# Attention stage: softmax-inverse stores issued from the scalar engine's DMA queue, scale loads issued earlier on the sync queue

A Trainium2 kernel in raw Bass, reviewed for correctness before it was run.

## The reference

~~~python
import math
import jax, jax.numpy as jnp
from jax import lax
import numpy as np
D_MODEL = 1024
BATCH = 1
SEQ = 2048
DEPTH = 1
EPS = 1e-6
GLA_HEADS = 4
GLA_DK = 48
GLA_DV = 96
GLA_QK_WIDTH = GLA_HEADS * GLA_DK
GLA_WIDTH = GLA_HEADS * GLA_DV
GLA_RANK = 16
GLA_GATE_NORM = 16.0
GLA_CHUNK = 64
FOX_HEADS = 6
FOX_DH = 64
FOX_WIDTH = FOX_HEADS * FOX_DH
FOX_BLOCK = 128
MEM_LEN = 256
MEM_HEADS = 4
MEM_DH = 64
MEM_WIDTH = MEM_HEADS * MEM_DH
MIX_WIDTH = GLA_WIDTH + FOX_WIDTH + MEM_WIDTH
IN_SPLITS = (GLA_QK_WIDTH, GLA_QK_WIDTH, GLA_WIDTH, GLA_RANK, GLA_WIDTH,
             FOX_WIDTH, FOX_WIDTH, FOX_WIDTH, FOX_HEADS, FOX_WIDTH,
             MEM_WIDTH, MEM_WIDTH)
IN_COLS = sum(IN_SPLITS)
kernel_name = "hymba_gla_fox_memory_block"
def rmsnorm(x, g):
    xf = x.astype(jnp.float32)
    y = xf * lax.rsqrt(jnp.mean(xf * xf, axis=-1, keepdims=True) + EPS)
    return (y * g.astype(jnp.float32)).astype(x.dtype)
def gla_chunked(q, k, v, log_a):
    B, T, H, K = q.shape
    V = v.shape[-1]
    C = GLA_CHUNK
    N = T // C
    f32 = jnp.float32
    def chunks(a):
        return a.astype(f32).reshape(B, N, C, H, -1).transpose(1, 0, 3, 2, 4)
    qc = chunks(q) * (K ** -0.5)
    kc, vc, gc = chunks(k), chunks(v), chunks(log_a)
    b = jnp.cumsum(gc, axis=3)
    b_last = b[:, :, :, -1:, :]
    q_dec = qc * jnp.exp(b)
    k_dec = kc * jnp.exp(-b)
    k_to_end = kc * jnp.exp(b_last - b)
    causal = jnp.tril(jnp.ones((C, C), f32))
    attn = jnp.einsum('nbhck,nbhsk->nbhcs', q_dec, k_dec) * causal
    o_intra = jnp.einsum('nbhcs,nbhsv->nbhcv', attn, vc)
    kv_chunk = jnp.einsum('nbhsk,nbhsv->nbhkv', k_to_end, vc)
    decay_chunk = jnp.exp(b_last[:, :, :, 0, :])
    def step(S, inp):
        kv_n, dec_n = inp
        return dec_n[..., None] * S + kv_n, S
    _, S_prev = lax.scan(step, jnp.zeros((B, H, K, V), f32), (kv_chunk, decay_chunk))
    o_inter = jnp.einsum('nbhck,nbhkv->nbhcv', q_dec, S_prev)
    o = (o_intra + o_inter).transpose(1, 0, 3, 2, 4).reshape(B, T, H, V)
    return o
def fox_attention(q, k, v, log_f):
    B, T, H, D = q.shape
    nb = T // FOX_BLOCK
    scale = D ** -0.5
    c = jnp.cumsum(log_f.astype(jnp.float32), axis=1).transpose(0, 2, 1)
    kh = k.transpose(0, 2, 1, 3)
    vh = v.transpose(0, 2, 1, 3)
    q_blocks = q.transpose(0, 2, 1, 3).reshape(B, H, nb, FOX_BLOCK, D).transpose(2, 0, 1, 3, 4)
    c_blocks = c.reshape(B, H, nb, FOX_BLOCK).transpose(2, 0, 1, 3)
    starts = jnp.arange(nb, dtype=jnp.int32) * FOX_BLOCK
    key_pos = jnp.arange(T, dtype=jnp.int32)
    def one_block(args):
        qb, cb, start = args
        s = jnp.einsum('bhqd,bhkd->bhqk', qb, kh).astype(jnp.float32) * scale
        s = s + cb[..., :, None] - c[..., None, :]
        q_pos = start + jnp.arange(FOX_BLOCK, dtype=jnp.int32)
        mask = key_pos[None, :] <= q_pos[:, None]
        p = jax.nn.softmax(jnp.where(mask, s, -jnp.inf), axis=-1)
        return jnp.einsum('bhqk,bhkd->bhqd', p.astype(vh.dtype), vh)
    out = lax.map(one_block, (q_blocks, c_blocks, starts))
    return out.transpose(1, 0, 3, 2, 4).reshape(B, T, H * D)
def memory_attention(q, mk, mv):
    B, T, H, D = q.shape
    s = jnp.einsum('bthd,bmhd->bhtm', q, mk).astype(jnp.float32) * (D ** -0.5)
    p = jax.nn.softmax(s, axis=-1)
    o = jnp.einsum('bhtm,bmhd->bthd', p.astype(mv.dtype), mv)
    return o.reshape(B, T, H * D)
def hybrid_layer(x, mem, norm_g, w_in, w_alpha_up, b_alpha, b_forget, gla_norm_g,
                 mem_norm_g, w_mem_kv, w_out):
    B, T, _ = x.shape
    h = rmsnorm(x, norm_g)
    proj = h @ w_in
    idx = [int(i) for i in np.cumsum(IN_SPLITS)[:-1]]
    (g_q, g_k, g_v, g_lr, g_gate, f_q, f_k, f_v, f_fg, f_gate,
     m_q, m_gate) = jnp.split(proj, idx, axis=-1)
    z_alpha = g_lr @ w_alpha_up + b_alpha
    log_a = jax.nn.log_sigmoid(z_alpha.astype(jnp.float32)) / GLA_GATE_NORM
    o_gla = gla_chunked(g_q.reshape(B, T, GLA_HEADS, GLA_DK),
                        g_k.reshape(B, T, GLA_HEADS, GLA_DK),
                        g_v.reshape(B, T, GLA_HEADS, GLA_DV),
                        log_a.reshape(B, T, GLA_HEADS, GLA_DK))
    o_gla = rmsnorm(o_gla, gla_norm_g).reshape(B, T, GLA_WIDTH).astype(x.dtype)
    o_gla = o_gla * jax.nn.silu(g_gate)
    log_f = jax.nn.log_sigmoid((f_fg + b_forget).astype(jnp.float32))
    o_fox = fox_attention(f_q.reshape(B, T, FOX_HEADS, FOX_DH),
                          f_k.reshape(B, T, FOX_HEADS, FOX_DH),
                          f_v.reshape(B, T, FOX_HEADS, FOX_DH), log_f)
    o_fox = o_fox.astype(x.dtype) * jax.nn.silu(f_gate)
    mkv = rmsnorm(mem, mem_norm_g) @ w_mem_kv
    M = mem.shape[1]
    mk, mv = jnp.split(mkv, 2, axis=-1)
    o_mem = memory_attention(m_q.reshape(B, T, MEM_HEADS, MEM_DH),
                             mk.reshape(B, M, MEM_HEADS, MEM_DH),
                             mv.reshape(B, M, MEM_HEADS, MEM_DH))
    o_mem = o_mem.astype(x.dtype) * jax.nn.silu(m_gate)
    mixed = jnp.concatenate([o_gla, o_fox, o_mem], axis=-1)
    return x + mixed @ w_out
def setup_inputs(seed: int = 0) -> dict:
    key = jax.random.key(seed)
    ks = jax.random.split(key, 14)
    f32 = jnp.float32
    nrm = lambda k, s: jax.random.normal(k, s, f32)
    return {
        "x": nrm(ks[0], (BATCH, SEQ, D_MODEL)),
        "mem": nrm(ks[1], (BATCH, MEM_LEN, D_MODEL)),
        "norm_g": 1.0 + 0.02 * nrm(ks[2], (DEPTH, D_MODEL)),
        "w_in": nrm(ks[3], (DEPTH, D_MODEL, IN_COLS)) * D_MODEL ** -0.5,
        "w_alpha_up": nrm(ks[4], (DEPTH, GLA_RANK, GLA_QK_WIDTH)) * GLA_RANK ** -0.5,
        "b_alpha": 0.1 * nrm(ks[5], (DEPTH, GLA_QK_WIDTH)),
        "b_forget": 2.0 + 0.5 * nrm(ks[6], (DEPTH, FOX_HEADS)),
        "gla_norm_g": 1.0 + 0.02 * nrm(ks[7], (DEPTH, GLA_DV)),
        "mem_norm_g": 1.0 + 0.02 * nrm(ks[8], (DEPTH, D_MODEL)),
        "w_mem_kv": nrm(ks[9], (DEPTH, D_MODEL, 2 * MEM_WIDTH)) * D_MODEL ** -0.5,
        "w_out": nrm(ks[10], (DEPTH, MIX_WIDTH, D_MODEL)) * MIX_WIDTH ** -0.5,
        "final_norm_g": 1.0 + 0.02 * nrm(ks[11], (D_MODEL,)),
    }
def reference(x, mem, norm_g, w_in, w_alpha_up, b_alpha, b_forget, gla_norm_g,
              mem_norm_g, w_mem_kv, w_out, final_norm_g):
    h = x
    for layer in range(DEPTH):
        h = hybrid_layer(h, mem, norm_g[layer], w_in[layer], w_alpha_up[layer],
                         b_alpha[layer], b_forget[layer], gla_norm_g[layer],
                         mem_norm_g[layer], w_mem_kv[layer], w_out[layer])
    return rmsnorm(h, final_norm_g)
_drawn_inputs = setup_inputs
def setup_inputs(seed=0):
    import zlib
    import numpy as np
    out = dict(_drawn_inputs(seed))
    spreads = {}
    factors = {'norm_g': 3.728,
     'b_alpha': 3.483,
     'gla_norm_g': 8.0,
     'mem_norm_g': 8.0,
     'final_norm_g': 2.829}
    for name, (base, spread) in spreads.items():
        noise = np.random.default_rng([zlib.crc32(name.encode()), seed]).standard_normal(out[name].shape)
        drawn = base * np.exp(spread * noise) if base else spread * noise
        out[name] = __import__('jax').numpy.asarray(drawn.astype(out[name].dtype))
    for name, factor in factors.items():
        out[name] = (out[name] * factor).astype(out[name].dtype)
    return out
~~~

## The kernel before

This version passed the check below.

Parts that the change does not touch are left out, as marked.

~~~python
import concourse.bass as bass
from concourse import mybir
from contextlib import ExitStack
F32 = mybir.dt.float32
F32R = mybir.dt.float32r
BF16 = mybir.dt.bfloat16
ALU = mybir.AluOpType
ACT = mybir.ActivationFunctionType
AX = mybir.AxisListType
P = 128
D = 1024
T = 2048
M = 256
KT = D // P
TT = T // P
EPS = 1e-6
CH = 512
NCH = T // CH
GLA_H, GLA_DK, GLA_DV, GLA_R, GLA_C, GLA_GATE = 4, 48, 96, 16, 64, 16.0
FOX_H, DH = 6, 64
MEM_H = 4
MIX_T = 8
TOK_C = FOX_H * DH + FOX_H + GLA_R
FGLR = FOX_H + GLA_R
NSPLIT, NGATE, NRAW = 8, 8, 6
NCOL = NSPLIT + NGATE + NRAW
IN = [192, 192, 384, 16, 384, 384, 384, 384, 6, 384, 256, 256]
OFF = [sum(IN[:i]) for i in range(len(IN) + 1)]
G_Q, G_K, G_V, G_LR, G_GATE, F_Q, F_K, F_V, F_FG, F_GATE, M_Q, M_GATE = OFF[:-1]
HI, LO = 0, 1
PASSES = [(HI, HI), (HI, LO), (LO, HI)]
class Scratch:
    def __init__(self, nc):
        def dram(name, shape, dt):
            return nc.dram_tensor(name, shape, dt).ap()
# ... lines 36 to 46 left out
class Pools:
# ... lines 48 to 55 left out
    def sb(self, name, shape, dt=F32, side="left"):
        return self.ctx.enter_context(self.nc.sbuf_tensor(f"{self.tag}_{name}", shape, dt, side=side))
    def ps(self, name, shape, dt=F32):
        return self.ctx.enter_context(self.nc.psum_tensor(f"{self.tag}_{name}", shape, dt))
    def sem(self, name):
        if self.cleared is None:
            return self.ctx.enter_context(self.nc.semaphore(f"{self.tag}_{name}"))
        sem = self.nc.alloc_semaphore(f"{self.tag}_{name}")
        self.cleared.append(sem)
        return sem
class Constants:
    MADE = 9
# ... lines 68 to 91 left out
def memory_keys_values(nc, scr, consts, tokens, mem, mem_norm_g, w_mem_kv):
    ident = consts.ident
    MT = M // P
    KV = 2 * MEM_H * DH
    QUARTERS = 4
    QK = KT // QUARTERS
# ... lines 98 to 241 left out
class TokenStage:
    RAW = 4
# ... lines 244 to 322 left out
def project_tokens(nc, scr, tk, hT, fglr, w_cols):
    V = FOX_H * DH
# ... lines 325 to 437 left out
class ColumnUnits:
    KINDS = ["raw"] * NRAW + ["gate"] * 3 + ["split"] * NSPLIT + ["gate"] * (NGATE - 3)
    FIRST_SPLIT = NRAW + 3
    UNITS = NCOL * NCH
    G0 = 36
    STEPS = T // P
# ... lines 444 to 456 left out
def columns_and_linear_attention(nc, scr, ident, gla_mask, tk, hT, fglr, w_cols, b_forget, w_alpha_up, b_alpha,
                                 gla_norm_g):
    CU = ColumnUnits
    R = 8
    NS = CU.STEPS
    HB = 64
    KR = HB + GLA_DK
    W2 = 2 * GLA_DV
    GV = GLA_H * GLA_DV
    RING = 4
    PAIRS = 2
    QKW = GLA_H * GLA_DK
    Z_UNITS = {10 + 2 * g: g for g in range(NCH)}
    LR_UNIT, CLEAR_UNIT = 7, 24
    gs = 1.0 / GLA_GATE
    ctx = ExitStack()
    with ctx:
# ... lines 474 to 504 left out
        S = [[k.sb(f"S{r}{p}", [KR, W2]) for p in range(PAIRS)] for r in range(RING)]
# ... lines 506 to 528 left out
        IN_DMAS = 16 * 5
        CLEARS = 4 + 1 + RING * PAIRS
        raw = scr.raw.rearrange("(j p) t -> j p t", p=P)
        with nc.Block() as block:
            @block.sync
            def _(sp):
# ... lines 535 to 568 left out
                def store_unit(u):
# ... lines 570 to 576 left out
                    else:
                        for i in (HI, LO):
                            sp.dma_start(scr.split[j - CU.FIRST_SPLIT, i, :, cols], stage[s][i][:, :]).then_inc(stored[s], 16)
                sp.wait_ge(pads, 2 * PAIRS)
                for p in range(PAIRS):
# ... lines 582 to 627 left out
            def _(pe):
                def decay_logits(g):
# ... lines 630 to 634 left out
                    for p in range(PAIRS):
                        nc.tensor.matmul(kvps[p][0:KR, :], wup[p][:, :], lr[:, g * CH:(g + 1) * CH], start=True, stop=True
                                         ).then_inc(z_done, 1)
                def key_side(n):
# ... lines 639 to 647 left out
                    for p in range(PAIRS):
                        mm = nc.tensor.matmul(aps[:, p * 2 * P:(p + 1) * 2 * P], kd[:, p, :],
                                              qpad[:, p, :, :].rearrange("r e t -> r (e t)"), start=True, stop=True)
                    mm.then_inc(attn_done, 1)
                def value_side(n):
# ... lines 653 to 658 left out
                def outputs(n):
# ... lines 660 to 662 left out
                    for p in range(PAIRS):
                        o = ops[:, p * W2:(p + 1) * W2]
                        for e in range(2):
# ... lines 666 to 668 left out
                            nc.tensor.matmul(o[GLA_C * e:GLA_C * (e + 1), :],
                                             qd[n % 2][:, p, GLA_C * e:GLA_C * (e + 1)], S[m % RING][p][:, :],
                                             start=True, stop=False, skip_group_check=True)
                        for e in range(2):
                            h = 2 * p + e
                            mm = nc.tensor.matmul(o[:, e * GLA_DV:(e + 1) * GLA_DV], am[:, h * P:(h + 1) * P],
                                                  vt[:, h * GLA_DV:(h + 1) * GLA_DV],
                                                  start=False, stop=True, skip_group_check=True)
                    mm.then_inc(o_done, 1)
                def chunk_states(n):
# ... lines 679 to 682 left out
                    for p in range(PAIRS):
                        for e in range(2):
                            rows = slice(GLA_C * e, GLA_C * (e + 1))
                            mm = nc.tensor.matmul(kvps[e][0:KR, p * W2:(p + 1) * W2], kt[rows, p * KR:(p + 1) * KR],
                                                  vt[rows, p * W2:(p + 1) * W2], start=True, stop=True)
                    mm.then_inc(kv_done, 1)
                def transposed_outputs(n):
# ... lines 690 to 700 left out
                for u in range(CU.UNITS):
# ... lines 702 to 704 left out
                    n, half_step = CU.step_at(u)
                    if n is not None:
                        if half_step == 0:
                            if n >= 1:
# ... lines 709 to 728 left out
            def _(act):
# ... lines 730 to 768 left out
                def evacuate(u):
                    j, c = divmod(u, NCH)
                    s = u % 2
                    if CU.KINDS[j] == "split":
                        act.wait_ge(projected, u + 1)
                        act.wait_ge(stored[s], CU.sent_before(u))
                        nc.scalar.activation(stage[s][HI][:, :].bitcast(F32R), cps[s][:, :], ACT.Copy).then_inc(hi_done, 1)
                    elif CU.KINDS[j] == "gate":
                        act.wait_ge(projected, u + 1)
                        act.wait_ge(stored[s], CU.sent_before(u))
# ... lines 779 to 789 left out
                for u in range(CU.UNITS):
                    if u in Z_UNITS:
                        softplus(Z_UNITS[u])
                    n, half_step = CU.step_at(u)
                    if n is not None:
                        if half_step == 0:
                            if 0 <= n < NS:
                                copy_values(n)
                                copy_keys(n)
                            if n >= 1:
                                squares(n - 1)
                        elif 0 <= n + 1 < NS:
                            exponentials(n + 1)
                    evacuate(u)
            @block.vector
            def _(dve):
# ... lines 806 to 887 left out
                def evacuate(u):
                    j, c = divmod(u, NCH)
                    s = u % 2
                    if CU.KINDS[j] == "split":
                        dve.wait_ge(hi_done, u - NCH * CU.FIRST_SPLIT + 1)
                        if c == 0:
                            dve.wait_ge(evacuated, u)
                        nc.vector.tensor_tensor(stage[s][LO][:, :].bitcast(F32R), cps[s][:, :], stage[s][HI][:, :],
                                                ALU.subtract).then_inc(evacuated, 1)
                    elif CU.KINDS[j] == "raw":
                        dve.wait_ge(projected, u + 1)
                        if u >= 2:
                            dve.wait_ge(stored[s], CU.sent_before(u))
                        nc.vector.tensor_copy(stage[s][HI][:, :], cps[s][:, :]).then_inc(evacuated, 1)
                def forget_sums():
# ... lines 903 to 906 left out
                    dve.wait_ge(dve_rows, 3)
                    nc.vector.tensor_tensor_scan(f, f, a, 0.0, ALU.add, ALU.max).then_inc(dve_rows, 1)
                dve.wait_ge(rows_copied, 1)
                dve.wait_ge(bias_loaded, 16)
                nc.vector.tensor_scalar(f, f, bf[:, 0:1], None, ALU.add).then_inc(dve_rows, 1)
                for u in range(CU.UNITS):
# ... lines 913 to 916 left out
                    n, half_step = CU.step_at(u)
                    if n is not None:
                        if half_step == 0:
                            if 0 <= n < NS:
# ... lines 921 to 934 left out
            def _(pool):
                def split(j):
                    s = j % 2
                    pool.wait_ge(cols_loaded[s], 16 * (j // 2 + 1))
# ... lines 939 to 1007 left out
                def split_mix(n):
# ... lines 1009 to 1014 left out
                    nc.gpsimd.tensor_tensor(mst[n % 2][LO][:, :, :], mx[:, :, :], mst[n % 2][HI][:, :, :].bitcast(F32),
                                            ALU.subtract).then_inc(mix_lo, 1)
                split(0)
                pool.dma_start(bf[:, :], b_forget.rearrange("a h -> h a")).then_inc(bias_loaded, 16)
                split(1)
                for p in range(PAIRS):
                    pool.memset(wup[p][:, :], 0.0).then_inc(pads, 1)
# ... lines 1022 to 1025 left out
                for u in range(CU.UNITS):
                    j, c = divmod(u, NCH)
                    if c == 0 and j >= 1 and j + 1 < NCOL:
                        split(j + 1)
                    if u == CLEAR_UNIT:
                        clear_tiles()
                    n, half_step = CU.step_at(u)
                    if n is not None:
                        if half_step == 0:
                            if n >= 1:
# ... lines 1036 to 1043 left out
class Ring:
    def __init__(self, it, per):
        self.it, self.per = it, per
    def at(self, n):
        return self.it * self.per + n
class FirstHead:
    def __init__(self, nc, ctx, scr, fox, e=0):
        self.scr, self.fox, self.e = scr, fox, e
        k = Pools(nc, ctx, f"{'fox' if fox else 'att'}{e}")
        W = T if fox else M
# ... lines 1054 to 1056 left out
        self.v = k.sb("v", [P, W // P, 2 * DH], F32R)
        self.zeroed, self.filled = k.sem("zeroed"), k.sem("filled")
        self.pieces = 1 if e else NCH
        self.loaded = [k.sem(f"loaded{g}") for g in range(self.pieces)]
    FILLS = property(lambda self: 2 if self.fox else 1)
    def loads_of(self, g):
# ... lines 1063 to 1079 left out
    def load_v(self, sp, r, g):
        head, v, scr = bass.ds(2 * r + self.e, 1), self.v, self.scr
        if self.fox:
            n = TT // self.pieces
            blocks = slice(n * g, n * (g + 1))
            self.send(sp, g, v[:, blocks, :], scr.fox_v[head, :, blocks, :].rearrange("a p b c -> (a p) b c"))
        elif g == 0:
            self.send(sp, g, v[:, :, :], scr.mem_v[head].rearrange("a p b c -> (a p) b c"))
    def load_qk(self, sp, r, g):
# ... lines 1089 to 1094 left out
        def part(tile, i):
            return scr.split[bass.ds(tile, 1), i, rows, cols].rearrange("a p t -> (a p) t")
        loads = [(qa[top, cols], part(qt, HI)), (qa[bottom, cols], part(qt, LO))]
        if fox:
            head = bass.ds(2 * r + e, 1)
            loads += [(ka[top, cols], part(r + 5, LO)), (ka[bottom, cols], part(r + 5, HI)),
                      (qb[top, cols], part(qt, HI)), (kb[top, cols], part(r + 5, HI)),
                      (qb[DH + 2:DH + 4, cols], scr.crow[0:2, head, cols].rearrange("i a t -> (i a) t")),
                      (kb[DH:DH + 2, cols], scr.crow[2:4, head, cols].rearrange("i a t -> (i a) t"))]
        elif g == 0:
            def key(i):
                return scr.mem_k[bass.ds(r, 1), i, rows, :].rearrange("a p t -> (a p) t")
# ... lines 1107 to 1109 left out
def softmax_attention(nc, scr, ident, ident_b, mask, first, opening, next_stages):
    fox = first.fox
    tag = "fox" if fox else "att"
    W = T if fox else M
    NB = W // P
    NG = T // CH
    ROUNDS = (FOX_H if fox else MEM_H) // 2
    SCALE = DH ** -0.5
    QT = CH // P
    PT = 4
    DEPTH = PT - 1 if fox else PT - 3
    AUX = DH
# ... lines 1122 to 1124 left out
                for c in range(g + 1):
                    yield hd, g, i, c, CH if c < g else P * (i + 1)
            else:
                yield hd, g, i, 0, W
    def key_units(hd, g):
        for j in range(4 * (g + 1) if fox else NB):
            yield hd, g, j, max(0, j - 4 * g) if fox else 0
    turns = [(0, g) for g in range(NG)] + [(1, g) for g in reversed(range(NG))]
    keys_of = lambda g: CH * (g + 1) if fox else W
    ctx = ExitStack()
    with ctx:
        k = Pools(nc, ctx, tag)
        second = FirstHead(nc, ctx, scr, fox, e=1)
        heads = (first, second)
        qa, qb, ka, kb, v = ([getter(x) for x in heads] for getter in (
            lambda x: x.qa, lambda x: x.qb, lambda x: x.ka, lambda x: x.kb, lambda x: x.v))
        prob = [k.sb(f"prob{b}", [P, QT, W]) for b in range(2)]
        pT = [[k.sb(f"pT{b}{i}", [P, CH], F32R) for i in (HI, LO)] for b in range(PT)]
        nmax = [k.sb(f"nmax{b}", [P, CH // P, 4]) for b in range(2)]
        nm = [k.sb(f"nm{b}", [P, CH // P]) for b in range(2)]
        rsum = [k.sb(f"rsum{b}", [P, CH // P]) for b in range(2)]
        rinv = [k.sb(f"rinv{b}", [P, CH // P]) for b in range(2)]
        gate = [k.sb(f"gate{b}", [DH, CH]) for b in range(2)]
        low = k.sb("low", [DH, CH])
        scale = [k.sb(f"scale{b}", [DH, CH]) for b in range(2)]
        o = [k.sb(f"o{b}", [DH, CH]) for b in range(2)]
        om = [[k.sb(f"om{b}{i}", [DH, CH], F32R) for i in (HI, LO)] for b in range(2)]
        sps = [k.ps(f"sps{b}", [P, CH]) for b in range(2)]
        TPS = 4
        tps = [k.ps(f"tps{b}", [P, CH]) for b in range(TPS)]
        ops = [k.ps(f"ops{b}", [P, CH]) for b in range(2)]
        names = ("pool_goes gate_scaled gate_loaded0 gate_loaded1 scored negated maxed expd transposed pt_hi pt_lo "
                 "weighed inverted inv_stored low_done added scale_loaded0 scale_loaded1 gated o_hi o_lo stored0 stored1 "
                 "sp_goes").split()
        (pool_goes, gate_scaled, gate_loaded0, gate_loaded1, scored, negated, maxed, expd, transposed, pt_hi, pt_lo,
         weighed, inverted, inv_stored, low_done, added, scale_loaded0, scale_loaded1, gated, o_hi, o_lo, stored0,
         stored1, sp_goes) = map(k.sem, names)
        gate_loaded, stored, scale_loaded = (gate_loaded0, gate_loaded1), (stored0, stored1), (scale_loaded0, scale_loaded1)
        n_scores = sum(len(list(score_units(*t))) for t in turns)
        n_keys = sum(len(list(key_units(*t))) for t in turns)
        n_turns = len(turns)
        def at_turn(t):
            return (sum(len(list(score_units(*x))) for x in turns[:t]),
                    sum(len(list(key_units(*x))) for x in turns[:t]))
        def plan(t, last):
            units = list(key_units(*turns[t]))
            ahead = [] if last and t + 1 == n_turns else list(score_units(*turns[(t + 1) % n_turns]))
            done, tiles, out = 0, 0, []
            for m in range(len(units)):
                upto = min(len(ahead), -(-len(ahead) * (m + 1) * (4 if fox else 3) // (3 * len(units))))
                ready = (done if fox and m + 1 < len(units) else upto) * QT // len(ahead) if ahead else 0
                out.append((units[m], list(range(done, upto)), list(range(tiles, ready))))
                done, tiles = upto, ready
            return ahead, out
        def ends(t, m):
            return t >= 1 and m == (3 if fox else 1)
        def rounds(eng, round_):
            with eng.Fori(0, ROUNDS - 1) as r:
                round_(r, False)
            round_(ROUNDS - 1, True)
        with nc.Block() as block:
            @block.sync
            def _(sp):
                def load_gate(r, t):
                    e, g = turns[t]
                    src = scr.gates[bass.ds(r + (3 if fox else 6), 1), DH * e:DH * (e + 1), g * CH:(g + 1) * CH]
                    sp.dma_start(gate[t % 2][:, :], src.rearrange("a p t -> (a p) t")).then_inc(gate_loaded[t % 2], 16)
                for head in opening[:1]:
                    head.first_loads(sp)
                load_gate(0, 0)
                load_gate(0, 1)
                second.first_loads(sp)
                for head in opening[1:]:
                    head.first_loads(sp)
                for stage in next_stages:
                    stage.first_loads(sp)
                def store_inverses(r, t):
                    b = t % 2
                    sp.wait_ge(inverted, r * n_turns + t + 1)
                    sp.wait_ge(gate_scaled, r * n_turns + max(t - 1, 0))
                    sp.sem_inc(sp_goes, 1)
                    sp.dma_start(scr.inv[b].rearrange("(i p) -> p i", p=P), rinv[b][:, :],
                                 allow_slow_non_contiguous=True).then_inc(inv_stored, 16)
                def load_scale(r, t):
                    b = t % 2
                    sp.wait_ge(inv_stored, 16 * (r * n_turns + t + 1))
                    sp.sem_inc(sp_goes, 1)
                    sp.dma_start(scale[b][:, :], scr.inv[b].partition_broadcast(DH)).then_inc(scale_loaded[b], 16)
                def round_(r, last):
                    for t, (e, g) in enumerate(turns):
                        if t + 1 < n_turns:
                            store_inverses(r, t + 1)
                        elif not last:
                            store_inverses(r + 1, 0)
                        sp.wait_ge(o_lo, r * n_turns + t + 1)
                        sp.sem_inc(sp_goes, 1)
                        for i in (HI, LO):
                            dst = scr.mix[i, 4 * g:4 * g + 4, DH * e:DH * (e + 1), bass.ds(r + (3 if fox else 6), 1), :]
                            sp.dma_start(dst.rearrange("a p b t -> p a (b t)"),
                                         om[t % 2][i][:, :].rearrange("p (a t) -> p a t", t=P).bitcast(F32)
                                         ).then_inc(stored[t % 2], 16)
                        if t + 1 < n_turns:
                            load_scale(r, t + 1)
                        elif not last:
                            load_scale(r + 1, 0)
                        if t + 2 < n_turns:
                            load_gate(r, t + 2)
                        elif not last:
                            load_gate(r + 1, t + 2 - n_turns)
                        if not last and t + 2 in (n_turns // 2, n_turns):
                            sp.wait_ge(scored, r * n_scores + at_turn(t + 2)[0])
                            sp.sem_inc(sp_goes, 1)
                            for piece in range(heads[e].pieces):
                                heads[e].load_qk(sp, r + 1, piece)
                        if not last and t + 1 in (n_turns // 2, n_turns):
                            for piece in range(heads[e].pieces):
                                heads[e].load_v(sp, r + 1, piece)
                store_inverses(0, 0)
                load_scale(0, 0)
                rounds(sp, round_)
                for b in range(2):
                    sp.wait_ge(stored[b], 16 * ROUNDS * n_turns)
            @block.tensor
            def _(pe):
                def round_(r, last, prologue=False):
                    S, K, G, E = Ring(r, n_scores), Ring(r, n_keys), Ring(r, n_turns), Ring(r, QT * n_turns)
                    def scores(u, n):
                        e, g, i, c, w = u
                        if i == 0 and c == 0 and e == 0:
                            pe.wait_ge(first.loaded[g], (r + 1 + n // n_scores) * 16 * first.loads_of(g))
                        if n == n_scores // 2:
                            pe.wait_ge(second.loaded[0], (r + 1) * 16 * second.loads_of(0))
                        if n >= 2:
                            pe.wait_ge(negated, S.at(n - 1))
                        qcols = slice((4 * g + i) * P, (4 * g + i + 1) * P)
                        wide = max(w, 2 * P)
                        kcols = slice(c * CH, c * CH + wide)
                        diagonal = fox and c == g
                        nc.tensor.matmul(sps[n % 2][:, 0:wide], qa[e][:, qcols], ka[e][:, kcols],
                                         start=True, stop=False)
                        if diagonal:
                            nc.tensor.matmul(sps[n % 2][:, w - P:w], ident_b[:, :], mask[:, :],
                                             start=False, stop=False, skip_group_check=True)
                        mm = nc.tensor.matmul(sps[n % 2][:, 0:wide], qb[e][:, qcols], kb[e][:, kcols],
                                              start=False, stop=True)
                        mm.then_inc(scored, 1)
                    def transposes(u, n, t, q0):
                        e, g, j, i0 = u
                        pe.wait_ge(pt_lo, K.at(max(n - TPS + 1, 0)))
                        for i in range(i0, QT):
                            if q0:
                                pe.wait_ge(expd, E.at(QT * t + i + 1))
                            mm = nc.tensor.transpose(tps[n % TPS][:, i * P:(i + 1) * P],
                                                     prob[t % 2][:, i, j * P:(j + 1) * P], ident[:, :])
                        mm.then_inc(transposed, 1)
                    def weigh(u, n, t, first, last):
                        e, g, j, i0 = u
                        if first:
                            pe.wait_ge(added, G.at(max(t - 1, 0)))
                        for i in (HI, LO):
                            if i == HI:
                                pe.wait_ge(pt_hi, K.at(n + 1))
                            else:
                                pe.wait_ge(pt_lo, K.at(n + 1))
                            mm = nc.tensor.matmul(ops[t % 2][:, i0 * P:CH], v[e][:, j, :], pT[n % PT][i][:, i0 * P:CH],
                                                  start=(first and i == HI), stop=(last and i == LO),
                                                  skip_group_check=True)
                        mm.then_inc(weighed, 1)
                    if prologue:
# ... lines 1294 to 1296 left out
                    waiting = []
                    for t in range(n_turns):
                        k0, s1 = at_turn(t)[1], at_turn(t + 1)[0]
                        ahead, steps = plan(t, last)
                        for m, (u, made, _) in enumerate(steps):
                            transposes(u, k0 + m, t, m == 0)
                            for a in made:
                                scores(ahead[a], s1 + a)
                            waiting.append((u, k0 + m, t, m == 0, m == len(steps) - 1))
                            if len(waiting) > DEPTH:
                                weigh(*waiting.pop(0))
                    for x in waiting:
                        weigh(*x)
                round_(0, False, prologue=True)
                rounds(pe, round_)
            @block.scalar
            def _(act):
                def round_(r, last, prologue=False):
                    K, G, E = Ring(r, n_keys), Ring(r, n_turns), Ring(r, QT * n_turns)
                    def exponentials(t, i):
                        w = keys_of(turns[t % n_turns][1]) - (CH - P * (i + 1) if fox else 0)
                        act.wait_ge(maxed, E.at(QT * t + i + 1))
                        nc.scalar.activation(prob[t % 2][:, i, 0:w], prob[t % 2][:, i, 0:w], ACT.Exp,
                                             bias=nm[t % 2][:, i:i + 1], scale=-1.0,
                                             accum_out=rsum[t % 2][:, i:i + 1]).then_inc(expd, 1)
                    def pt_high(u, n):
                        e, g, j, i0 = u
                        act.wait_ge(transposed, K.at(n + 1))
                        act.wait_ge(weighed, K.at(max(n - PT + 1, 0)))
                        nc.scalar.activation(pT[n % PT][HI][:, i0 * P:CH], tps[n % TPS][:, i0 * P:CH], ACT.Copy
                                             ).then_inc(pt_hi, 1)
                    def low_half(t):
                        act.wait_ge(weighed, K.at(at_turn(t + 1)[1]))
                        act.wait_ge(added, G.at(t))
                        nc.scalar.activation(low[:, :], ops[t % 2][DH:P, :], ACT.Copy).then_inc(low_done, 1)
                    if prologue:
                        for i in range(QT):
                            exponentials(0, i)
                        return
                    for t in range(n_turns):
                        k0 = at_turn(t)[1]
                        for m, (u, _, tiles) in enumerate(plan(t, last)[1]):
                            pt_high(u, k0 + m)
                            for i in tiles:
                                exponentials(t + 1, i)
                            if ends(t, m):
                                low_half(t - 1)
                    low_half(n_turns - 1)
                round_(0, False, prologue=True)
                rounds(act, round_)
            @block.vector
            def _(dve):
                def round_(r, last, prologue=False):
                    S, K, G, E = Ring(r, n_scores), Ring(r, n_keys), Ring(r, n_turns), Ring(r, QT * n_turns)
                    def negate(u, n, t):
                        e, g, i, c, w = u
                        dve.wait_ge(scored, S.at(n + 1))
                        if t >= 1 and i == 0 and c == 0:
                            dve.wait_ge(transposed, K.at(at_turn(t - 1)[1]))
                        nc.vector.tensor_scalar(prob[t % 2][:, i, c * CH:c * CH + w], sps[n % 2][:, 0:w], -SCALE, None,
                                                ALU.mult, ALU.min, accum_out=nmax[t % 2][:, i, c:c + 1]
                                                ).then_inc(negated, 1)
                        if c == (g if fox else 0):
                            dve.wait_ge(negated, S.at(n + 1))
                            nc.vector.tensor_reduce(nm[t % 2][:, i:i + 1], nmax[t % 2][:, i, 0:c + 1], AX.X, ALU.min
                                                    ).then_inc(maxed, 1)
                    def pt_low(u, n):
                        e, g, j, i0 = u
                        dve.wait_ge(pt_hi, K.at(n + 1))
                        nc.vector.tensor_tensor(pT[n % PT][LO][:, i0 * P:CH], tps[n % TPS][:, i0 * P:CH],
                                                pT[n % PT][HI][:, i0 * P:CH].bitcast(F32), ALU.subtract
                                                ).then_inc(pt_lo, 1)
                    def invert(t):
                        dve.wait_ge(expd, E.at(QT * (t + 1)))
                        dve.wait_ge(inv_stored, 16 * G.at(max(t - 1, 0)))
                        nc.vector.reciprocal(rinv[t % 2][:, :], rsum[t % 2][:, :]).then_inc(inverted, 1)
                    def add(t):
                        dve.wait_ge(low_done, G.at(t + 1))
                        dve.wait_ge(o_lo, G.at(max(t - 1, 0)))
                        nc.vector.tensor_tensor(o[t % 2][:, :], ops[t % 2][0:DH, :], low[:, :], ALU.add
                                                ).then_inc(added, 1)
                    if prologue:
                        for n, u in enumerate(score_units(*turns[0])):
                            negate(u, n, 0)
                        return
                    for t in range(n_turns):
                        k0, s1 = at_turn(t)[1], at_turn(t + 1)[0]
                        ahead, steps = plan(t, last)
                        invert(t)
                        for m, (u, made, _) in enumerate(steps):
# ... lines 1387 to 1389 left out
                            if ends(t, m):
                                add(t - 1)
                    add(n_turns - 1)
                for head in opening:
                    head.first_fill(nc.vector)
                round_(0, False, prologue=True)
                rounds(dve, round_)
            @block.gpsimd
            def _(pool):
                second.first_fill(pool)
                pool.wait_ge(second.filled, second.FILLS)
                def round_(r, last):
                    G = Ring(r, n_turns)
                    def gated_output(t):
                        b = t % 2
                        pool.wait_ge(gate_loaded[b], 16 * (r * (n_turns // 2) + t // 2 + 1))
                        pool.wait_ge(scale_loaded[b], 16 * (r * (n_turns // 2) + t // 2 + 1))
                        nc.gpsimd.tensor_tensor(gate[b][:, :], scale[b][:, :], gate[b][:, :], ALU.mult
                                                ).then_inc(gate_scaled, 1)
                        pool.wait_ge(gate_scaled, G.at(t + 1))
                        pool.wait_ge(added, G.at(t + 1))
                        nc.gpsimd.tensor_tensor(o[b][:, :], o[b][:, :], gate[b][:, :], ALU.mult).then_inc(gated, 1)
                        pool.wait_ge(gated, G.at(t + 1))
                        pool.wait_ge(stored[b], 32 * (r * (n_turns // 2) + t // 2))
                        pool.sem_inc(pool_goes, 1)
                        nc.gpsimd.tensor_scalar(om[b][HI][:, :], o[b][:, :], 1.0, 1.0, ALU.mult, ALU.mult).then_inc(o_hi, 1)
                        pool.wait_ge(o_hi, G.at(t + 1))
                        nc.gpsimd.tensor_tensor(om[b][LO][:, :], o[b][:, :], om[b][HI][:, :].bitcast(F32),
                                                ALU.subtract).then_inc(o_lo, 1)
                    for t in range(n_turns):
                        for m, (u, _, _) in enumerate(plan(t, last)[1]):
                            if ends(t, m):
                                gated_output(t - 1)
                    gated_output(n_turns - 1)
                rounds(pool, round_)
class OutWeights:
    RAW = 3
    def __init__(self, nc, ctx, w_out, final_norm_g):
# ... lines 1428 to 1430 left out
        self.raw = [k.sb(f"raw{s}", [P, D]) for s in range(self.RAW)]
        self.loaded, self.g_loaded = [k.sem(f"loaded{s}") for s in range(self.RAW)], k.sem("g_loaded")
    def load(self, sp, kk):
        sp.dma_start(self.raw[kk % self.RAW][:, :], self.w_out[0, kk * P:(kk + 1) * P, :]
# ... lines 1435 to 1440 left out
def project_out(nc, scr, out, x, weights):
    x_t = x[0].rearrange("(t p) d -> t p d", p=P)
    out_t = out[0].rearrange("(t p) d -> t p d", p=P)
    NC = D // CH
    RAW, w_raw, g = weights.RAW, weights.raw, weights.g
    ctx = ExitStack()
    with ctx:
# ... lines 1448 to 1454 left out
        names = ("w_hi w_lo mix_loaded0 mix_loaded1 x_loaded0 x_loaded1 projected added "
                 "squared mean_done filled rstd_done normed stored0 stored1 sp_goes").split()
        (w_hi, w_lo, mix_loaded0, mix_loaded1, x_loaded0, x_loaded1, projected, added,
         squared, mean_done, filled, rstd_done, normed, stored0, stored1, sp_goes) = map(k.sem, names)
        w_loaded, mix_loaded = weights.loaded, (mix_loaded0, mix_loaded1)
        x_loaded, stored = (x_loaded0, x_loaded1), (stored0, stored1)
        with nc.Block() as block:
            @block.sync
            def _(sp):
# ... lines 1464 to 1475 left out
                with sp.Fori(1, TT // 2) as h:
                    for s in range(2):
                        t = 2 * h + s
                        sp.wait_ge(projected, t - 1)
                        sp.sem_inc(sp_goes, 1)
                        sp.wait_ge(added, t - 1)
                        sp.sem_inc(sp_goes, 1)
                        load(t, s)
            @block.tensor
            def _(pe):
                def tile(h, s, first):
                    t = 2 * h + s
                    pe.wait_ge(mix_loaded[s], 32 * (h + 1))
                    if not first:
                        pe.wait_ge(added, t - 1)
                    for kk in range(MIX_T):
# ... lines 1492 to 1499 left out
                for s in range(2):
                    tile(0, s, True)
                with pe.Fori(1, TT // 2) as h:
                    for s in range(2):
# ... lines 1504 to 1548 left out
def hymba_block(nc, out, x, mem, norm_g, w_cols, w_tok, w_alpha_up, b_alpha, b_forget, gla_norm_g, mem_norm_g,
# ... lines 1550 to 1552 left out
    with ctx:
# ... lines 1554 to 1567 left out
        weights_out = OutWeights(nc, ctx, w_out, final_norm_g)
        fox_head, att_ctx = FirstHead(nc, ctx, scr, fox=True), ExitStack()
        with att_ctx:
            att_head = FirstHead(nc, att_ctx, scr, fox=False)
# ... lines 1572 to 1574 left out
_OUTS = [((1, T, D), "float32")]
# ... lines 1576 to 1588 left out
def kernel(**inputs):
# ... lines 1590 to 1594 left out
    for name, a in laid_out(inputs).items():
        arrays[f"in_{name}"] = a
        args[name] = nc.dram_tensor(f"in_{name}", a.shape, mybir.dt.from_np(a.dtype), kind="ExternalInput").ap()
    shape, dtype = _OUTS[0]
    out = nc.dram_tensor("out_0", shape, mybir.dt.from_np(np.dtype(dtype)), kind="ExternalOutput").ap()
# ... lines 1600 to 1603 left out
~~~

## The change

Each turn's reciprocal row sums travel from `rinv` through the DRAM scratch `scr.inv` and return broadcast into `scale`. The change takes the store off the sync engine, where it queued behind other waits, and issues it from the scalar engine just after the first `pt_high` of the turn. The sync engine then only issues the broadcast load, now before it waits for the turn's output, so the scale should arrive sooner. Reuse of the buffers stays guarded by `inverted`, `gate_scaled` and `inv_stored`.

~~~diff
--- before.py
+++ after.py
@@ -1154,12 +1154,12 @@
         tps = [k.ps(f"tps{b}", [P, CH]) for b in range(TPS)]
         ops = [k.ps(f"ops{b}", [P, CH]) for b in range(2)]
         names = ("pool_goes gate_scaled gate_loaded0 gate_loaded1 scored negated maxed expd transposed pt_hi pt_lo "
                  "weighed inverted inv_stored low_done added scale_loaded0 scale_loaded1 gated o_hi o_lo stored0 stored1 "
-                 "sp_goes").split()
+                 "sp_goes act_goes").split()
         (pool_goes, gate_scaled, gate_loaded0, gate_loaded1, scored, negated, maxed, expd, transposed, pt_hi, pt_lo,
          weighed, inverted, inv_stored, low_done, added, scale_loaded0, scale_loaded1, gated, o_hi, o_lo, stored0,
-         stored1, sp_goes) = map(k.sem, names)
+         stored1, sp_goes, act_goes) = map(k.sem, names)
         gate_loaded, stored, scale_loaded = (gate_loaded0, gate_loaded1), (stored0, stored1), (scale_loaded0, scale_loaded1)
         n_scores = sum(len(list(score_units(*t))) for t in turns)
         n_keys = sum(len(list(key_units(*t))) for t in turns)
         n_turns = len(turns)
@@ -1197,37 +1197,27 @@
                 for head in opening[1:]:
                     head.first_loads(sp)
                 for stage in next_stages:
                     stage.first_loads(sp)
-                def store_inverses(r, t):
-                    b = t % 2
-                    sp.wait_ge(inverted, r * n_turns + t + 1)
-                    sp.wait_ge(gate_scaled, r * n_turns + max(t - 1, 0))
-                    sp.sem_inc(sp_goes, 1)
-                    sp.dma_start(scr.inv[b].rearrange("(i p) -> p i", p=P), rinv[b][:, :],
-                                 allow_slow_non_contiguous=True).then_inc(inv_stored, 16)
                 def load_scale(r, t):
                     b = t % 2
                     sp.wait_ge(inv_stored, 16 * (r * n_turns + t + 1))
+                    sp.wait_ge(gate_scaled, r * n_turns + max(t - 1, 0))
                     sp.sem_inc(sp_goes, 1)
                     sp.dma_start(scale[b][:, :], scr.inv[b].partition_broadcast(DH)).then_inc(scale_loaded[b], 16)
                 def round_(r, last):
                     for t, (e, g) in enumerate(turns):
                         if t + 1 < n_turns:
-                            store_inverses(r, t + 1)
+                            load_scale(r, t + 1)
                         elif not last:
-                            store_inverses(r + 1, 0)
+                            load_scale(r + 1, 0)
                         sp.wait_ge(o_lo, r * n_turns + t + 1)
                         sp.sem_inc(sp_goes, 1)
                         for i in (HI, LO):
                             dst = scr.mix[i, 4 * g:4 * g + 4, DH * e:DH * (e + 1), bass.ds(r + (3 if fox else 6), 1), :]
                             sp.dma_start(dst.rearrange("a p b t -> p a (b t)"),
                                          om[t % 2][i][:, :].rearrange("p (a t) -> p a t", t=P).bitcast(F32)
                                          ).then_inc(stored[t % 2], 16)
-                        if t + 1 < n_turns:
-                            load_scale(r, t + 1)
-                        elif not last:
-                            load_scale(r + 1, 0)
                         if t + 2 < n_turns:
                             load_gate(r, t + 2)
                         elif not last:
                             load_gate(r + 1, t + 2 - n_turns)
@@ -1238,9 +1228,8 @@
                                 heads[e].load_qk(sp, r + 1, piece)
                         if not last and t + 1 in (n_turns // 2, n_turns):
                             for piece in range(heads[e].pieces):
                                 heads[e].load_v(sp, r + 1, piece)
-                store_inverses(0, 0)
                 load_scale(0, 0)
                 rounds(sp, round_)
                 for b in range(2):
                     sp.wait_ge(stored[b], 16 * ROUNDS * n_turns)
@@ -1328,16 +1317,25 @@
                     def low_half(t):
                         act.wait_ge(weighed, K.at(at_turn(t + 1)[1]))
                         act.wait_ge(added, G.at(t))
                         nc.scalar.activation(low[:, :], ops[t % 2][DH:P, :], ACT.Copy).then_inc(low_done, 1)
+                    def store_inverses(t):
+                        b = t % 2
+                        act.wait_ge(inverted, G.at(t + 1))
+                        act.wait_ge(gate_scaled, G.at(max(t - 1, 0)))
+                        act.sem_inc(act_goes, 1)
+                        act.dma_start(scr.inv[b].rearrange("(i p) -> p i", p=P), rinv[b][:, :],
+                                      allow_slow_non_contiguous=True).then_inc(inv_stored, 16)
                     if prologue:
                         for i in range(QT):
                             exponentials(0, i)
                         return
                     for t in range(n_turns):
                         k0 = at_turn(t)[1]
                         for m, (u, _, tiles) in enumerate(plan(t, last)[1]):
                             pt_high(u, k0 + m)
+                            if m == 0:
+                                store_inverses(t)
                             for i in tiles:
                                 exponentials(t + 1, i)
                             if ends(t, m):
                                 low_half(t - 1)
~~~

## The check

The check is the build for the chip, then a run in the instruction-level simulator with its race detector on. The run must end, and the outputs must be finite and agree with the reference within bounds. The ways it can end:

A. it passes
B. a data race: two accesses to the same memory (SBUF, PSUM or DRAM) that nothing orders, a PSUM bank conflict among them
C. a semaphore race: a wait that different increments can meet, or an increment or clear that is not ordered with a wait and can change what the wait sees
D. deadlock or hang: instructions wait on each other for ever, whether the build finds the cycle, the simulator stops, or the run times out
E. NaN or inf turns up in an output or on the way
F. wrong values: finite, but they differ from the reference by more than the check allows
G. a read of memory that was never written or still holds another tile's data, or an access out of bounds
H. the build refuses the kernel: no space, an operand or instruction that the hardware rules do not allow, or a check of the builder such as low-precision accumulation
I. the chip stops the program with an error

## The review, before the run

Notation: turn t of a round, b = t % 2, counts relative to the round.

**`scr.inv[b]` (DRAM).** Store t overwrites what load t-2 read. `act.wait_ge(gate_scaled, G.at(max(t - 1, 0)))` means Pool has scaled turn t-2, so that load has landed. Safe.

**`scale[b]`.** Load t overwrites what Pool read in turn t-2. The new `sp.wait_ge(gate_scaled, r * n_turns + max(t - 1, 0))` covers it. `scale_loaded` is split by parity, so each copy has at most one load in flight. Safe.

**`rinv[b]`.** The store reads it after `inverted` reaches t+1. DVE rewrites it two turns later behind `dve.wait_ge(inv_stored, 16 * G.at(max(t - 1, 0)))`. This is safe only if `inv_stored` counts stores in order.

**Counts.** ACT issues one store per turn, 8 per round, none in the prologue. Loads are one at the start plus one per turn except the final one, so thresholds and totals agree. `act_goes` is never waited on, like `sp_goes`.

**Deadlock.**
- ACT at turn t needs `inverted` t+1. DVE's `invert(t)` needs exponentials that ACT issued in turn t-1.
- ACT also needs turn t-2 scaled, which needs load t-2. SP issues that at the start of its turn t-3, after store t-2 from ACT turn t-2.
- At a round boundary SP waits in `load_scale(r + 1, 0)` for ACT's first store of round r+1. The path to that store uses the first head's operands, already reloaded in SP turns 2 and 3. It also needs the last turn scaled, whose scale and gate loads were issued in SP turns 6 and 5.
- The second head's `v` reload comes after this wait, and the next scores to need it are in PE turn 3 of the new round. No cycle found.

**`inv_stored`: least trusted.** It is one semaphore shared by every store. Previously SP ran store t, then `load_scale(t)` with `sp.wait_ge(inv_stored, 16 * (r * n_turns + t + 1))`, then store t+1. Only one store could be outstanding. Now ACT issues the stores and never waits on `inv_stored`.

Check whether another chain proves store 0 finished before store 1 is issued in round 0:
- `inverted >= 2` comes from `invert(1)`, which waits for `inv_stored >= 16 * 0`.
- `gate_scaled >= G.at(0)` is 0 and proves nothing.
- ACT's own order passes through exponentials, `pt_high` and `low_half(0)`. The last needs `weighed` and `added >= 0`. Neither depends on scale or store 0.
- DVE's `add(0)` waits for `o_lo >= 0`. PE's first weigh of turn 1 waits for `added >= 0`.

Nothing orders them. In general, store t is guaranteed only that store t-2 landed, because `gate_scaled >= t - 1` reaches back through load t-2. Stores t-1 and t can therefore both be outstanding on one counter.

SP's wait for 16 in `load_scale(0, 0)` can then be met by store 1's increment, or by a mix of both, with store 0 incomplete. The load could read `scr.inv[0]` too early. `invert(2)` waits for the same 16 before overwriting `rinv[0]`, so it has the same ambiguity.

The Trainium skill's page on DMA says DMAs from one issuing engine do not complete in FIFO order, and asks for one semaphore per in-flight slot. Using the ACT queue for both stores closes nothing. Three other streams here are split by parity (`gate_loaded0/1`, `scale_loaded0/1`, `stored0/1`). `inv_stored` did without only because SP serialised it.

A turn of compute will usually outlast the small store, so values would probably be right. A detector that follows ordering rather than timing should still object.

**Other.** Shapes, dtypes and the arithmetic are unchanged. An ACT-issued plain copy is legal, and one more semaphore per stage is a small cost.

A 21%, B 7%, C 62%, D 4%, E 0.5%, F 1.5%, G 1%, H 2%, I 1%.

Forecast: C.

## The result

The version failed with a semaphore race.

~~~text
SemaphoreRace: DVE (I-7549) waits for semaphore $197 att_inv_stored >= 16, which can be met by Activation (I-7144) (incremented it to 16) and also by Activation (I-7162) (incremented it to 32): on hardware the wait may pass after either.
~~~

## The repair

A later version passed the same check. Against the failing version:

~~~diff
--- before.py
+++ after.py
@@ -1148,24 +1148,25 @@
         low = k.sb("low", [DH, CH])
         scale = [k.sb(f"scale{b}", [DH, CH]) for b in range(2)]
         o = [k.sb(f"o{b}", [DH, CH]) for b in range(2)]
         om = [[k.sb(f"om{b}{i}", [DH, CH], F32R) for i in (HI, LO)] for b in range(2)]
         sps = [k.ps(f"sps{b}", [P, CH]) for b in range(2)]
         TPS = 4
         tps = [k.ps(f"tps{b}", [P, CH]) for b in range(TPS)]
         ops = [k.ps(f"ops{b}", [P, CH]) for b in range(2)]
         names = ("pool_goes gate_scaled gate_loaded0 gate_loaded1 scored negated maxed expd transposed pt_hi pt_lo "
-                 "weighed inverted inv_stored low_done added scale_loaded0 scale_loaded1 gated o_hi o_lo stored0 stored1 "
+                 "weighed inverted inv_stored0 inv_stored1 low_done added scale_loaded0 scale_loaded1 gated o_hi o_lo stored0 stored1 "
                  "sp_goes act_goes").split()
         (pool_goes, gate_scaled, gate_loaded0, gate_loaded1, scored, negated, maxed, expd, transposed, pt_hi, pt_lo,
-         weighed, inverted, inv_stored, low_done, added, scale_loaded0, scale_loaded1, gated, o_hi, o_lo, stored0,
+         weighed, inverted, inv_stored0, inv_stored1, low_done, added, scale_loaded0, scale_loaded1, gated, o_hi, o_lo, stored0,
          stored1, sp_goes, act_goes) = map(k.sem, names)
-        gate_loaded, stored, scale_loaded = (gate_loaded0, gate_loaded1), (stored0, stored1), (scale_loaded0, scale_loaded1)
+        gate_loaded, stored = (gate_loaded0, gate_loaded1), (stored0, stored1)
+        scale_loaded, inv_stored = (scale_loaded0, scale_loaded1), (inv_stored0, inv_stored1)
         n_scores = sum(len(list(score_units(*t))) for t in turns)
         n_keys = sum(len(list(key_units(*t))) for t in turns)
         n_turns = len(turns)
         def at_turn(t):
             return (sum(len(list(score_units(*x))) for x in turns[:t]),
                     sum(len(list(key_units(*x))) for x in turns[:t]))
         def plan(t, last):
             units = list(key_units(*turns[t]))
             ahead = [] if last and t + 1 == n_turns else list(score_units(*turns[(t + 1) % n_turns]))
@@ -1194,19 +1195,19 @@
                 load_gate(0, 0)
                 load_gate(0, 1)
                 second.first_loads(sp)
                 for head in opening[1:]:
                     head.first_loads(sp)
                 for stage in next_stages:
                     stage.first_loads(sp)
                 def load_scale(r, t):
                     b = t % 2
-                    sp.wait_ge(inv_stored, 16 * (r * n_turns + t + 1))
+                    sp.wait_ge(inv_stored[b], 16 * (r * (n_turns // 2) + t // 2 + 1))
                     sp.wait_ge(gate_scaled, r * n_turns + max(t - 1, 0))
                     sp.sem_inc(sp_goes, 1)
                     sp.dma_start(scale[b][:, :], scr.inv[b].partition_broadcast(DH)).then_inc(scale_loaded[b], 16)
                 def round_(r, last):
                     for t, (e, g) in enumerate(turns):
                         if t + 1 < n_turns:
                             load_scale(r, t + 1)
                         elif not last:
                             load_scale(r + 1, 0)
@@ -1318,19 +1319,19 @@
                         act.wait_ge(weighed, K.at(at_turn(t + 1)[1]))
                         act.wait_ge(added, G.at(t))
                         nc.scalar.activation(low[:, :], ops[t % 2][DH:P, :], ACT.Copy).then_inc(low_done, 1)
                     def store_inverses(t):
                         b = t % 2
                         act.wait_ge(inverted, G.at(t + 1))
                         act.wait_ge(gate_scaled, G.at(max(t - 1, 0)))
                         act.sem_inc(act_goes, 1)
                         act.dma_start(scr.inv[b].rearrange("(i p) -> p i", p=P), rinv[b][:, :],
-                                      allow_slow_non_contiguous=True).then_inc(inv_stored, 16)
+                                      allow_slow_non_contiguous=True).then_inc(inv_stored[b], 16)
                     if prologue:
                         for i in range(QT):
                             exponentials(0, i)
                         return
                     for t in range(n_turns):
                         k0 = at_turn(t)[1]
                         for m, (u, _, tiles) in enumerate(plan(t, last)[1]):
                             pt_high(u, k0 + m)
                             if m == 0:
@@ -1360,19 +1361,19 @@
                                                     ).then_inc(maxed, 1)
                     def pt_low(u, n):
                         e, g, j, i0 = u
                         dve.wait_ge(pt_hi, K.at(n + 1))
                         nc.vector.tensor_tensor(pT[n % PT][LO][:, i0 * P:CH], tps[n % TPS][:, i0 * P:CH],
                                                 pT[n % PT][HI][:, i0 * P:CH].bitcast(F32), ALU.subtract
                                                 ).then_inc(pt_lo, 1)
                     def invert(t):
                         dve.wait_ge(expd, E.at(QT * (t + 1)))
-                        dve.wait_ge(inv_stored, 16 * G.at(max(t - 1, 0)))
+                        dve.wait_ge(inv_stored[t % 2], 16 * (r * (n_turns // 2) + t // 2))
                         nc.vector.reciprocal(rinv[t % 2][:, :], rsum[t % 2][:, :]).then_inc(inverted, 1)
                     def add(t):
                         dve.wait_ge(low_done, G.at(t + 1))
                         dve.wait_ge(o_lo, G.at(max(t - 1, 0)))
                         nc.vector.tensor_tensor(o[t % 2][:, :], ops[t % 2][0:DH, :], low[:, :], ALU.add
                                                 ).then_inc(added, 1)
                     if prologue:
                         for n, u in enumerate(score_units(*turns[0])):
                             negate(u, n, 0)
~~~

## Why

**The fault.** Every reciprocal store adds 16 to one counter: `.then_inc(inv_stored, 16)`. The change moved these stores from the sync engine to the scalar engine, out from behind the wait that had kept them one at a time.

Before the change, SP issued store t, then `load_scale` with `sp.wait_ge(inv_stored, 16 * (r * n_turns + t + 1))`, and only afterwards store t+1. At most one store was ever outstanding, so a total of 16 meant that store 0 had landed. After the change, ACT issues the stores and never waits on `inv_stored`. SP's wait remains, but it no longer precedes the next store in any engine's program.

**The message.** The waiter is `dve.wait_ge(inv_stored, 16 * G.at(max(t - 1, 0)))` in `invert`. With 8 turns per round, the threshold is 0 for t = 0 and t = 1 of round 0, 16 for t = 2, and at least 32 in every later turn. The named wait is therefore `invert(2)` of round 0, in the stage tagged `att`. At 16 per store, the increments to 16 and 32 are the first two stores, t = 0 and t = 1.

Nothing makes store 1 wait for store 0:
- Its wait `act.wait_ge(inverted, G.at(t + 1))` needs `invert(1)`, whose own threshold on `inv_stored` is 0.
- Its wait on `gate_scaled` is for `G.at(0)`, also 0 in round 0.

By the time `invert(2)` reaches its wait, both stores have been issued. It first waits for all exponentials of turn 2. ACT issues those in its turn 1, after `store_inverses(1)` at `m == 0`. Sixteen of the thirty-two counts can then come from either store, as the message says, or on hardware from a mix of the two.

The wait protects `rinv[0]`, which store 0 reads and `invert(2)` overwrites. SP's `load_scale(0, 0)` waits for the same 16 before reading `scr.inv[0]`, and has the same weakness.

**The repair.** It splits the counter by buffer parity. The store line becomes `.then_inc(inv_stored[b], 16)`. Both waits are rewritten to count only stores of their own parity: `16 * (r * (n_turns // 2) + t // 2 + 1)` for the load and `16 * (r * (n_turns // 2) + t // 2)` for `invert`.

Now `invert(2)` waits for 16 on `inv_stored[0]`, and store 1 increments `inv_stored[1]`. The next store on `inv_stored[0]` is store 2. It needs `inverted >= 3`, which `invert(2)` itself produces after its wait, so it cannot meet that wait early. For the load, store t+2 waits for `gate_scaled` to reach t+1, so turn t has been scaled and `load_scale(t)` has already passed. Each counter has at most one store outstanding.

This is a cure: each threshold now proves that the particular store has landed. The edits to `names`, the unpacking and the regrouped tuples only carry the new semaphores. `act_goes`, the `gate_scaled` waits and the earlier place of `load_scale` stay as they were in the failing version, so they did not cause this message.

**Not settled.** The message names one wait, so it does not show whether SP's wait would also be reported. Nor does it show what the `fox` stage would give, though both come from the same function. Making ACT wait for the previous store before issuing the next should also remove the ambiguity; that is not run.

## On a chip

It could do harm: the Trainium skill's DMA page says stores from one issuing engine need not complete in order, and reports stale data on trn2 when two in-flight DMAs shared one semaphore. By the code, SP could then load `scr.inv[0]` before store 0 landed, or DVE could overwrite `rinv[0]` while store 0 still reads it. No chip run is shown, and a turn of compute between the stores may hide the fault most of the time.

## The review in hindsight

The review was right. The deciding step was to ask whether any chain proves store 0 finished before store 1 is issued, and to put round-0 numbers into each wait: `inverted >= 2` through a threshold of 0, and `gate_scaled >= G.at(0)`, also 0. It also found that `invert(2)` waits for the same 16, which is the wait the tool named.

Two flaws are real but harmless. It says that ACT's order towards store 1 "passes through exponentials, `pt_high` and `low_half(0)`". In the code `store_inverses(1)` runs at `m == 0` of turn 1, while `ends` puts `low_half(0)` at `m == 1` or `m == 3`, so it comes later and is not on the path.

It also says "store t is guaranteed only that store t-2 landed". That chain runs through `load_scale(t - 2)`, whose wait is on the same ambiguous counter, so strictly even that much is not proved.

## What to carry to other kernels

When a DMA moves to another engine's queue, list the waits that its old place in program order supplied, and check which of them still stand before the next DMA of the stream. If two DMAs of one stream can now be outstanding, a shared completion count below their joint total no longer says which one landed. One cure is to give each buffer its own semaphore, recount every threshold against it, and check that the next DMA on that semaphore cannot be issued before the waits for the previous one have passed, or before its issuer is ordered after the previous one's completion. Put first-round numbers into the remaining waits, since a threshold clamped to 0 orders nothing.
